# A change to a kernel

A Trainium2 kernel in raw Bass. Each change is traced through the code before it is run; then its result is given, and at the end why.

## The inputs

From the reference program:

~~~python
D_MODEL = 1024
BATCH = 1
SEQ = 256
DEPTH = 2
MEM_LEN = 256
HEAD_DIM = 64
MIX_WIDTH = 2 * D_MODEL
SSD_WIDTH = MIX_WIDTH // 2
RWKV_WIDTH = MIX_WIDTH - SSD_WIDTH
SSD_HEADS = SSD_WIDTH // HEAD_DIM
SSD_GROUPS = 2
SSD_STATE = 128
SSD_CONV = 4
SSD_CHUNK = 128
SSD_XBC = SSD_WIDTH + 2 * SSD_GROUPS * SSD_STATE
SSD_IN = SSD_WIDTH + SSD_XBC + SSD_HEADS
RWKV_HEADS = RWKV_WIDTH // HEAD_DIM
RWKV_DECAY_LORA = 64
RWKV_ICLR_LORA = 64
RWKV_GATE_LORA = 128
RWKV_IN = 3 * RWKV_WIDTH + RWKV_DECAY_LORA + RWKV_ICLR_LORA + RWKV_GATE_LORA
EVEN_IN = SSD_IN + RWKV_IN
MOBA_HEADS = D_MODEL // HEAD_DIM
MOBA_BLOCK = 256
MOBA_TOPK = 3
MOBA_QBLOCK = 128
XATTN_HEADS = 4
XATTN_HEAD_DIM = D_MODEL // XATTN_HEADS
FFN_RAW = -(-8 * D_MODEL // 3)
FFN_HIDDEN = -(-FFN_RAW // 256) * 256
N_EVEN = (DEPTH + 1) // 2
N_ODD = DEPTH // 2
DEEPNORM_ALPHA = (2 * DEPTH) ** 0.25
DEEPNORM_BETA = (8 * DEPTH) ** -0.25
LN_EPS = 1e-5
RMS_EPS = 1e-5
RWKV_LNX_EPS = 64e-5
GRID_W = 64
def setup_inputs(seed=0):
    out = dict(first_inputs(seed))
    for name, value in second_inputs(seed + 1).items():
        if name != "x":
            out[name + "_2"] = value
    return out
def setup_inputs(seed=0):
    import zlib
    import numpy as np
    out = dict(_drawn_inputs(seed))
    spreads = {}
    factors = {'ada_b_2': 3.432,
     'norm_mix_2': 6.793,
     'norm_ffn_2': 6.605,
     'conv_b1_2': 8.0,
     'conv_dw_b_2': 8.0,
     'conv_norm_2': 8.0}
    for name, (base, spread) in spreads.items():
        noise = np.random.default_rng([zlib.crc32(name.encode()), seed]).standard_normal(out[name].shape)
        drawn = base * np.exp(spread * noise) if base else spread * noise
        out[name] = jnp.asarray(drawn.astype(out[name].dtype))
    for name, factor in factors.items():
        out[name] = (out[name] * factor).astype(out[name].dtype)
    return out
~~~

## The kernel

This version passes the check below. Parts that the changes do not touch are left out, as marked.

~~~python
import itertools
import math
from contextlib import ExitStack
import numpy as np
import concourse.bass as bass
from concourse import mybir
F32 = mybir.dt.float32
F32R = mybir.dt.float32r
ACT = mybir.ActivationFunctionType
ALU = mybir.AluOpType
AX = mybir.AxisListType
P = 128
D = 1024
DT = D // P
T = 256
C = 128
NC = T // C
HD = 64
NH = D // HD
XBC_T = 12
RW_T = 26
FFN_T = 22
SLOT = 16 * P
RING = 3
# ... lines 25 to 30 stand in the diff
KAPPA = math.exp(-0.5)
CONV_W = 31
PAD = CONV_W // 2
NEG = -1e30
NORM_TILES = 8 * T
VECTORS = [
    ("conv_w", 4 * XBC_T), ("conv_b", XBC_T), ("ssd_d", 8), ("ssd_g", 8), ("mu", RW_T), ("w0", 8),
    ("a0", 8), ("k_k", 8), ("k_a", 8), ("r_k", 8), ("lnx_g", 8), ("lnx_b", 8),
    ("mix_g", 16), ("mix_b", 16), ("xa_g", 16), ("xa_b", 16), ("ffn_g", 16), ("ffn_b", 16),
    ("cond", 16), ("ada_b", 96), ("norm_mix", 16), ("norm_ffn", 16), ("conv_b1", 16),
    ("conv_dw", CONV_W * 8), ("conv_dw_b", 8), ("conv_norm", 8), ("heads", 2), ("decay", 8),
]
VOFF, _o = {}, 0
for _n, _c in VECTORS:
    VOFF[_n] = (_o, _c)
    _o += _c
NVEC = _o
CONSTS = ["ident", "ones", "ones_model", "ones_half", "head_sum", "head_mean", "upper_strict", "upper",
          "lev0"] + [f"lev{k}" for k in range(1, 7)] + ["swap", "cond_sum"]
COFF = {n: i * P for i, n in enumerate(CONSTS)}
def shape_constants():
    s, t = np.arange(P)[:, None], np.arange(P)[None, :]
    out = {"ident": s == t, "ones": np.ones((P, P)), "ones_model": np.full((P, P), 1 / D),
           "ones_half": np.full((P, P), 1 / 512), "head_sum": s // HD == t // HD,
           "head_mean": (s // HD == t // HD) / HD, "upper_strict": s < t, "upper": s <= t}
    for k in range(7):
        b = 1 << k
        lev = (s // (2 * b) == t // (2 * b)) & (s % (2 * b) < b) & (t % (2 * b) >= b)
        out[f"lev{k}"] = lev
    out["cond_sum"] = (s % 32 == t) & (t < 2)
    out["swap"] = np.where(s == t + 64, -1.0, 0.0) + np.where(t == s + 64, 1.0, 0.0)
    return np.concatenate([out[n].astype(np.float32) for n in CONSTS], axis=1)
def attention_masks():
    q = np.arange(P)[:, None, None] + P * np.arange(2)[None, :, None]
    k = np.arange(T)[None, None, :]
    return np.where(k <= q, 0.0, NEG).astype(np.float32).reshape(P, 2 * T)
def retention_constants():
    m, t = np.arange(T)[:, None], np.arange(T)[None, :]
    fwd = np.concatenate([t + T - m, np.abs(t - m)])
    bwd = np.concatenate([T - t + m, np.abs(t - m)])
    seen_f, seen_b = (m <= t), (m >= t)
    def tiles(a):
        return a.reshape(-1, P, T).transpose(1, 0, 2).reshape(P, -1)
    dist = np.concatenate([tiles(fwd), tiles(bwd), tiles(seen_f), tiles(seen_b)], axis=1)
    inv = (np.float32(10000.0) ** (-np.arange(64, dtype=np.float32) / np.float32(64))).astype(np.float32)
    tok = np.arange(T)
    tabs = []
    for pos in (tok // 64, tok % 64):
        ang = (pos[None, :].astype(np.float32) * inv[:, None]).astype(np.float32)
        ang = np.concatenate([ang, ang], axis=0)
        tabs += [np.cos(ang), np.sin(ang)]
    order = [tabs[0], tabs[2], tabs[1], tabs[3]]
    return dist.astype(np.float32), np.concatenate(order, axis=1).astype(np.float32)
class Matrix:
    def __init__(self, name, slabs, kt=8, mo=2, row0=0):
        self.name, self.slabs, self.kt, self.mo, self.row0 = name, slabs, kt, mo, row0
        self.size = kt * mo * P
        self.share = -(-kt * mo // PARTS)
    def blocks(self, part):
        return range(self.share * part, min(self.share * part + self.share, self.kt * self.mo))
    def words(self, part):
        b = self.blocks(part)
        return b.start * P, b.stop * P
SIDE = 12
EPS_AT = {EPS5: 0, EPS6: 1}
IN_ORDER = [("xbc", 0), ("z", 0), ("xbc", 1), ("z", 1), ("xbc", 2), ("z", 2), ("xbc", 3), ("z", 3), ("xbc", 4), ("xbc", 5),
            ("rw", 12)] + [("rw", r) for r in range(12)]
M_IN = Matrix("w_in", len(IN_ORDER))
M_ADA = Matrix("w_ada", 48)
M_MIXA, M_MIXB = Matrix("w_mix0", 4), Matrix("w_mix0", 4, row0=4)
M_XQ, M_XO = ([Matrix(f"{w}{l}", 4) for l in range(2)] for w in ("w_xq", "w_xo"))
M_KV = [[Matrix("w_kv0", n, row0=r) for r, n in ((0, 4), (4, 4))], [Matrix("w_kv1", n, row0=r) for r, n in ((0, 3), (3, 1), (4, 1), (5, 3))]]
M_W13 = [Matrix(f"w13_{l}", 22) for l in range(2)]
M_W2 = [Matrix(f"w2_{l}", 16, 11, 1) for l in range(2)]
M_Q, M_K, M_V = (Matrix("w_qkv", 4, row0=4 * i) for i in range(3))
M_AOUT = Matrix("w_aout", 4)
M_C1, M_C2 = Matrix("w_c1", 8), Matrix("w_c2", 4)
M_GU0 = [Matrix("gu_0", 11, row0=11 * i) for i in range(2)]
M_DOWN0 = [Matrix("down_0", 8, 11, 1, row0=8 * i) for i in range(2)]
M_RQ, M_RK, M_RV, M_RG = (Matrix("w_ret", n, row0=r) for n, r in ((4, 0), (4, 4), (8, 8), (8, 16)))
M_ROUT = Matrix("w_rout", 8, 16, 1)
M_GU1, M_DOWN1 = Matrix("gu_1", 22), Matrix("down_1", 16, 11, 1)
class Marks:
# ... lines 114 to 116 left out
    def sem(self, group):
        if group not in self.sems:
            self.sems[group] = self.ctx.enter_context(self.nc.semaphore(group))
# ... lines 120 to 132 left out
    def prev(self, group):
        return self.sem(group), self.count[group]
# ... lines 135 to 148 left out
class Kernel:
    def __init__(self, nc, ctx, dram, out, marks):
        self.nc, self.ctx, self.dram, self.out, self.m = nc, ctx, dram, out, marks
        self.pe, self.act, self.dve, self.pool, self.sp = nc.tensor, nc.scalar, nc.vector, nc.gpsimd, nc.sync
        self.names = 0
        self.top = BASE
        self.vec = self.new("vectors", NVEC)
        self.con = self.new("constants", P * len(CONSTS))
        self.X = self.new("x", DT * T)
        self.ring = [self.new(f"ring{i}", SLOT) for i in range(RING)]
        self.piece_hi = [self.new(f"piece_hi{i}", PIECE, F32R) for i in range(PIECES)]
        self.piece_lo = [self.new(f"piece_lo{i}", PIECE, F32R) for i in range(PIECES)]
        self.mods = self.new("mods", 2 * 48 * 2)
        self.eps = self.new("eps", 8)
        self.cond32 = self.new("cond_columns", DT * 32)
        self.psum = ctx.enter_context(nc.psum_tensor("psum", [P, 8, 512], F32))
        self.norm_at = self.top
        self.norm_tiles, self.rstd, self.gains = self.new("norm_tiles", NORM_TILES), self.new("rstd", 2 * T), self.new("gains", 4 * 16)
        self.first_free = self.top
        self.order, self.rounded, self.unrounded, self.cut, self.fetched = [], [], {}, {}, 0
        self.hi_at = self.lo_at = 0
    def place(self, name, words, where, dt=F32):
        self.names += 1
        self.top = where + (words + 7) // 8 * 8
        assert self.top <= SBUF, (name, self.top)
        return self.nc.alloc_sbuf_tensor_at(f"{name}_{self.names}", [P, words], dt, offset=4 * where)
    def new(self, name, words, dt=F32):
        return self.place(name, words, self.top, dt)
    def split(self, name, words):
        return Split(self.new(name + "_hi", words, F32R), self.new(name + "_lo", words, F32R))
    def vv(self, name, lo=0, n=None):
        o, c = VOFF[name]
        return self.vec[:, o + lo:o + (c if n is None else lo + n)]
    def cc(self, name):
        return self.con[:, COFF[name]:COFF[name] + P]
    def bank(self, i, lo=0, n=512):
        return self.psum[:, i, lo:lo + n]
    def banks(self, i, n):
        return self.psum[:, i:i + n, :].rearrange("p b n -> p (b n)")
class Split:
    def __init__(self, hi, lo):
        self.hi, self.lo = hi, lo
    def __getitem__(self, sl):
        return self.hi[:, sl], self.lo[:, sl]
class Linear:
    def __init__(self, k, name, m, x, n, kind="feature", halves=1, out_by="act", freed=(), ready=None, bank0=0, depth=None, behind_of=None):
        self.behind_of = [f"{behind_of}.out{r}" for r in range(4)] if isinstance(behind_of, str) else behind_of
        self.k, self.name, self.m, self.x, self.n, self.kind = k, name, m, x, n, kind
        self.halves, self.out_by, self.freed, self.ready, self.bank0 = halves, out_by, freed, ready, bank0
        self.nb = max(1, (m.mo * n + 511) // 512)
        self.depth = depth or (4 if halves == 1 else 2) // self.nb
        self.results = m.slabs // halves
        self.behind = None
        self.first = len(k.rounded)
        self.by_tiles = bool(ready) and len(ready) > 1 and m.kt == DT and m.mo == 2
        if self.by_tiles:
            k.cut[len(k.order)] = (0, 2, 1, 3)
        k.rounded += range(len(k.order), len(k.order) + m.slabs)
        k.order += [(m, j) for j in range(m.slabs)]
    def parts_from(self, kk):
        step = self.m.kt // len(self.ready) if self.ready and self.halves == 1 else DT
        return self.ready[kk // step:kk // step + 1] if self.ready and kk % step == 0 else []
    def bank(self, j):
        return self.bank0 + j // self.halves % self.depth * self.nb
    def result(self, j):
        b, n = self.bank(j), self.m.mo * self.n
        return self.k.psum[:, b, 0:n] if self.nb == 1 else self.k.banks(b, self.nb)
    def last_piece(self, j):
        return PARTS * (self.first + j + 1)
def sp_weights(k):
    sp, m = k.sp, k.m
    place = {s: i for i, s in enumerate(k.rounded)}
    for s, (w, j) in enumerate(k.order):
        if s >= RING:
            if s - RING in place:
                sp.wait_ge(m.sem("piece_lo"), PARTS * (place[s - RING] + 1))
            else:
                sp.wait_ge(*m.at(k.unrounded[s - RING]))
        sp.dma_start(k.ring[s % RING][:, 0:w.size], k.dram[w.name][w.row0 + j, :, :]).then_inc(*m.up(f"slot_full{s % RING}", by=16))
def slot_full(k, s):
    return k.m.sem(f"slot_full{s % RING}"), 16 * (s // RING + 1)
# ... lines 230 to 238 stand in the diff
            act.wait_ge(*slot_full(k, s))
        if p >= PIECES:
            act.wait_ge(m.sem("piece_used"), p - PIECES + 1)
        act.activation(k.piece_hi[p % PIECES][:, 0:hi - lo], k.ring[s % RING][:, lo:hi], ACT.Copy).then_inc(*m.up("piece_hi"))
        k.hi_at += 1
def act_round(k, slab):
    act_piece(k, PARTS * slab + PARTS - 1)
def ahead(k, slab):
    nxt = slab + 1
# ... lines 248 to 254 stand in the diff
        dve.tensor_tensor(k.piece_lo[p % PIECES][:, 0:hi - lo], k.ring[s % RING][:, lo:hi],
                          k.piece_hi[p % PIECES][:, 0:hi - lo].bitcast(F32), ALU.subtract).then_inc(*m.up("piece_lo"))
        k.lo_at += 1
def dve_rest(k, slab):
    dve_piece(k, PARTS * slab + PARTS - 1)
def mm3(pe, out, a, c, start, stop):
    for q, (l, r) in enumerate(((a[0], c[0]), (a[0], c[1]), (a[1], c[0]))):
        ins = pe.matmul(out, l, r, start=start and q == 0, stop=stop and q == 2)
    return ins
def pe_piece(k, L, j, part):
    pe, w, n, x = k.pe, L.m, L.n, L.x
    p = (PARTS * (L.first + j) + part) % PIECES
    hi, lo = k.piece_hi[p], k.piece_lo[p]
    b0, kpart = L.bank(j), j % L.halves
    if L.kind == "feature":
        for t in w.blocks(part):
            mt, kk = t // w.kt, t % w.kt
            out = k.psum[:, b0 + mt * n // 512, mt * n % 512:mt * n % 512 + n]
            c = (t - w.blocks(part).start) * P
            if j == 0 and mt == 0:
                after(k, pe, *L.parts_from(kk))
            ins = mm3(pe, out, (hi[:, c:c + P], lo[:, c:c + P]), x(kk + kpart * w.kt), kpart == 0 and kk == 0,
                      kpart == L.halves - 1 and kk == w.kt - 1)
    else:
        for tt in range(n // P):
            out = k.psum[:, b0 + tt // 2, tt % 2 * 256:tt % 2 * 256 + 256]
            for kk in range(DT // PARTS):
                xk = tuple(a[:, tt * P:tt * P + P] for a in x(DT // PARTS * part + kk))
                ins = mm3(pe, out, xk, (hi[:, kk * 256:kk * 256 + 256], lo[:, kk * 256:kk * 256 + 256]),
                          part == 0 and kk == 0 and tt % 2 == 0, part == PARTS - 1 and kk == DT // PARTS - 1 and tt % 2 == 1)
    return ins
def pe_tiles(k, L, half):
    pe, n = k.pe, L.n
    for kk in range(4 * half, 4 * half + 4):
        after(k, pe, *L.parts_from(kk))
        for mt in range(2):
            p = (PARTS * L.first + 2 * half + mt) % PIECES
            c = kk % 4 * P
            out = k.psum[:, L.bank(0) + mt * n // 512, mt * n % 512:mt * n % 512 + n]
            first, last = (True, True) if L.nb == 2 else (mt == 0, mt == 1)
            ins = mm3(pe, out, (k.piece_hi[p][:, c:c + P], k.piece_lo[p][:, c:c + P]), L.x(kk), kk == 0 and first, kk == DT - 1 and last)
    return ins
def pe_slab(k, L, j, ops=iter(())):
    pe, m = k.pe, k.m
    by = 2 if j == 0 and L.by_tiles else 1
    for part in range(0, PARTS, by):
        p = PARTS * (L.first + j) + part
        pe.wait_ge(m.sem("piece_lo"), p + by)
        if part == 0 and j % L.halves == 0:
            r = j // L.halves
            if r == 0:
                for label in L.freed:
                    pe.wait_ge(*m.at(label))
            if r >= L.depth:
                pe.wait_ge(*m.at(f"{L.name}.out{r - L.depth}"))
            elif L.behind_of:
                pe.wait_ge(*m.at(L.behind_of[r]))
        ins = pe_tiles(k, L, part // 2) if by == 2 else pe_piece(k, L, j, part)
        ins.then_inc(*m.up("piece_used", by=by))
        next(ops, None)
def pe_warm(k, n, bank=7):
    for _ in range(n):
        k.pe.matmul(k.bank(bank), k.cc("ident"), k.con[:, 0:512], start=True, stop=True)
def pe_linear(k, L):
    for j in range(L.m.slabs):
        pe_slab(k, L, j)
        if L.behind and j % L.halves == L.halves - 1:
            L.behind.pe_behind(j // L.halves)
    k.m.name(f"{L.name}.multiplied", "piece_used")
def act_linear(k, L, take=None, ops=iter(())):
    for j in range(L.m.slabs):
        for part in range(PARTS):
            act_piece(k, PARTS * ahead(k, L.first + j) + part)
            next(ops, None)
        if take and j % L.halves == L.halves - 1:
            k.act.wait_ge(k.m.sem("piece_used"), L.last_piece(j))
            take(j // L.halves, L.result(j))
        if L.behind and j % L.halves == L.halves - 1:
            L.behind.act_behind(j // L.halves)
def dve_linear(k, L, take=None):
# ... lines 335 to 354 left out
class Start:
# ... lines 356 to 377 left out
    def dve(self):
# ... lines 379 to 387 left out
        dve.wait_ge(*m.prev("start_dve"))
        dve.wait_ge(*m.at("silu_cond"))
        dve.tensor_copy(tiles(k.cond32[:, :], 32)[:, :, 0:2], tiles(self.scond[:, :], 2)).then_inc(*m.up("start_dve", "cond32"))
class Ssd:
# ... lines 392 to 496 left out
    def dve_slot(self, slot):
        k, m, dve = self.k, self.k.m, self.k.dve
        d16 = self.d16
        def chain():
            dve.wait_ge(*m.prev("ssd_dve"))
# ... lines 502 to 561 left out
    def dve_convolve(self, t):
# ... lines 563 to 567 left out
        for w in range(4):
# ... lines 569 to 571 left out
            else:
                dve.wait_ge(*m.prev("conv_dve"))
# ... lines 574 to 576 left out
    def dve_differences(self, n, a, c, g):
# ... lines 578 to 580 left out
        if g == 0:
            dve.wait_ge(*m.prev("ssd_dve"))
            dve.tensor_copy(dT[:, :], k.psum[:, 2, 0:32]).then_inc(*m.up("ssd_dve"))
        dve.tensor_tensor(self.cb[n % 2][:, :], k.bank(2, 32, C), k.cc("upper"), ALU.mult).then_inc(*m.up("ssd_dve", f"ssd.cb{n}"))
        dve.wait_ge(*m.prev("ssd_dve"))
# ... lines 586 to 592 left out
        dve.wait_ge(*m.prev("ssd_dve"))
# ... lines 594 to 645 left out
    def dve_tail(self):
# ... lines 647 to 653 left out
        dve.wait_ge(*m.prev("ssd_dve"))
# ... lines 655 to 771 left out
def in_turn(*parts):
    left = list(parts)
    while left:
# ... lines 775 to 794 left out
class Rwkv:
# ... lines 796 to 831 left out
    def dve_scans(self, tt):
        k, m, dve = self.k, self.k.m, self.k.dve
        for t in tt:
# ... lines 835 to 837 left out
            ins.then_inc(*m.up("rwkv_dve"))
# ... lines 839 to 848 left out
    def act_prepare(self):
# ... lines 850 to 857 left out
        act.wait_ge(*m.prev("rwkv_act"))
# ... lines 859 to 862 left out
    def pool_prepare(self):
# ... lines 864 to 866 left out
        pool.wait_ge(*m.prev("rwkv_pool"))
        pool.tensor_tensor(tiles(self.AK[:, :], T), tiles(self.AK[:, :], T), cols(k.vv("k_a"), T), ALU.mult).then_inc(*m.up("rwkv_pool", "rwkv.ak"))
    def dve_prepare(self):
        k, m, dve = self.k, self.k.m, self.k.dve
        def chain():
            dve.wait_ge(*m.prev("rwkv_dve"))
        after(k, dve, "shifted", "ssd.end_in")
        dve.tensor_tensor(tiles(self.KK[:, :], T), tiles(self.Kr, T), cols(k.vv("k_k"), T), ALU.mult).then_inc(*m.up("rwkv_dve", "rwkv.kk_raw"))
# ... lines 875 to 877 left out
        dve.tensor_copy(self.edge[:, 0:16], q3[:, :, C // 2 - 1]).then_inc(*m.up("rwkv_dve"))
        dve.wait_ge(*k.m.at("rwkv.kk_norm"))
        dve.tensor_scalar(self.SQ[:, :], k.banks(0, 4), 1e-24, None, ALU.max).then_inc(*m.up("rwkv_dve", "rwkv.kk_max"))
        for t in range(DT):
# ... lines 882 to 884 left out
            dve.tensor_tensor(two, two, cols(self.edge[:, 2 * t:2 * t + 2], C), ALU.subtract).then_inc(*m.up("rwkv_dve", f"rwkv.cs{t}"))
        chain()
        e3 = self.edge[:, :].rearrange("p (w t c) -> p w t c", w=2, c=2)
        dve.tensor_tensor(e3[:, 1, :, 0], q3.rearrange("p (t c) n -> p t c n", c=2)[:, :, 0, C - 1], e3[:, 0, :, 1], ALU.add).then_inc(*m.up("rwkv_dve"))
        after(k, dve, "rwkv.kk_inv", "rwkv.ak")
        for t in range(DT):
            kk, bv, kr = (tile_of(a, t) for a in (self.KK, self.BV, self.Kr))
            dve.tensor_tensor(kk, kk, tile_of(self.SQ, t), ALU.mult).then_inc(*m.up("rwkv_dve"))
            dve.scalar_tensor_tensor(kr, tile_of(self.AK, t), 1.0, kr, ALU.add, ALU.mult)
            chain()
            dve.tensor_tensor(bv, bv, kk, ALU.mult).then_inc(*m.up("rwkv_dve", f"rwkv.prepared{t}"))
# ... lines 896 to 1014 left out
    def dve_pairs(self, w):
# ... lines 1016 to 1020 left out
        for q in range(w.p, DT, 2):
            cs, rr, kr, bv, kk = (tile_of(a, q) for a in (self.CS, self.Rr, self.Kr, self.BV, self.KK))
            dve.wait_ge(*m.prev("rwkv_dve"))
            dve.tensor_tensor(DE, cs, tile_of(self.SG, q), ALU.subtract).then_inc(*m.up("rwkv_dve", f"rw{q}.de_in"))
# ... lines 1025 to 1029 left out
            dve.scalar_tensor_tensor(w.ar4[:, :, 0, :], tiles(kk, C), -1.0, tiles(DE, C), ALU.mult, ALU.mult).then_inc(*m.up("rwkv_dve", f"rw{q}.aa"))
            yield
            dve.wait_ge(*m.at(f"rw{q}.gb_p"))
            dve.tensor_tensor(tiles(w.GB[:, :], 256), two, rows(up2, 4), ALU.mult).then_inc(*m.up("rwkv_dve", f"rw{q}.gb"))
            dve.wait_ge(*m.prev("rwkv_dve"))
            dve.tensor_tensor(t4, w.gb4[:, :, 0, :], rows(k.cc("lev0"), 4), ALU.mult).then_inc(*m.up("rwkv_dve"))
            dve.wait_ge(*m.prev("rwkv_dve"))
            dve.tensor_tensor(t4, t4, rows(k.cc("ident"), 4), ALU.add).then_inc(*m.up("rwkv_dve", f"rw{q}.xt0"))
            yield
            dve.wait_ge(*m.at(f"rw{q}.gk_p"))
            dve.tensor_tensor(tiles(w.GK[:, :], 256), two, rows(up2, 4), ALU.mult).then_inc(*m.up("rwkv_dve", f"rw{q}.gk"))
            dve.scalar_tensor_tensor(kk, rr, k.vv("r_k", q, 1), kr, ALU.mult, ALU.mult).then_inc(*m.up("rwkv_dve", f"rw{q}.rk"))
            yield
            yield
            for lev in range(1, 7):
                yield
                if lev < 6:
                    dve.wait_ge(*m.at(f"rw{q}.q{lev}"))
                    dve.tensor_tensor(w.XI[:, :], w.XI[:, :], k.bank(w.L1), ALU.add).then_inc(*m.up("rwkv_dve", f"rw{q}.x{lev}"))
                dve.wait_ge(*m.at(f"rw{q}.qt{lev}"))
                dve.tensor_tensor(w.XT[:, :], w.XT[:, :], k.bank(w.L2), ALU.add).then_inc(*m.up("rwkv_dve", f"rw{q}.xt{lev}"))
                yield
            for c in range(NC):
# ... lines 1053 to 1055 left out
                if c == 0:
                    after(k, dve, f"rw{q}.st_p", "rwkv.fac")
                    dve.scalar_tensor_tensor(w.ST, k.bank(w.L2, 0, P), self.fac[:, q:q + 1], k.cc("head_sum"), ALU.mult, ALU.mult).then_inc(*m.up("rwkv_dve", f"rw{q}.st"))
# ... lines 1059 to 1062 left out
                ins.then_inc(*m.up("rwkv_dve", f"rw{q}.y{c}"))
                yield
            dve.wait_ge(*m.at(f"rw{q}.bonus_p"))
            dve.tensor_tensor(kk, tile_of(self.Vr, q), k.bank(w.L0, 0, T), ALU.mult).then_inc(*m.up("rwkv_dve", f"rw{q}.bonus"))
# ... lines 1067 to 1094 left out
    def dve_loop(self):
        in_turn(self.dve_pairs(self.pairs[0]), self.skewed(self.dve_pairs(self.pairs[1])), in_row(self.ssd.dve_tail(), self.ada.dve()))
        self.k.m.name("rwkv.loop.dve", "rwkv_dve")
    def pool_loop(self):
        in_turn(self.pool_pairs(self.pairs[0]), self.skewed(self.pool_pairs(self.pairs[1])))
        self.k.m.name("rwkv.loop.pool", "rwkv_pool")
    HALVES = (range(0, 4), range(4, 8))
    def pe_finish(self):
        k, m, pe, st = self.k, self.k.m, self.k.pe, self.st
        after(k, pe, "rwkv.loop.dve", "rwkv.loop.act")
        for h in range(2):
            self.heads_of(self.CS, h, f"rwkv.ym{h}")
        pe_warm(k, 2, 3)
        pe_slab(k, self.A, 0)
        for h in range(2):
            pe.wait_ge(*m.at(f"rwkv.y_sq{h}"))
            self.heads_of(self.SG, h, f"rwkv.yv{h}")
        pe_slab(k, self.A, 1)
        pe_slab(k, self.A, 2)
        after(k, pe, "load.g2", "rwkv.y_ln1")
        for kk in range(DT):
            ins = pe.matmul(k.bank(4 + kk // 2, kk % 2 * T, T), st.g2[:, kk * P:kk * P + P], self.gl, start=True, stop=True)
        ins.then_inc(*m.up("rwkv_pe", "rwkv.g"))
        pe_slab(k, self.A, 3)
        pe.wait_ge(*m.at("mixa.out0"))
        pe_warm(k, 4, 0)
    def heads_of(self, src, h, label):
        k = self.k
        for kk in self.HALVES[h]:
            ins = k.pe.matmul(k.bank(4 + kk // 2, kk % 2 * T, T), k.cc("head_mean"), tile_of(src, kk), start=True, stop=True)
        ins.then_inc(*k.m.up("rwkv_pe", label))
    def act_finish(self):
        k, m, act, st = self.k, self.k.m, self.k.act, self.st
        after(k, act, "ssd.end", "rwkv.loop.pe", "rwkv.loop.dve", "rwkv.loop.pool")
        act.activation(self.msA.hi[:, :], st.mix[:, :], ACT.Copy).then_inc(*m.up("rwkv_act", "rwkv.ms_hi"))
        act_round(k, self.A.first)
        for h in range(2):
            w = slice(h * 4 * T, h * 4 * T + 4 * T)
            act.wait_ge(*m.at(f"rwkv.y_c{h}"))
            act.activation(self.SG[:, w], self.CS[:, w], ACT.Square).then_inc(*m.up("rwkv_act", f"rwkv.y_sq{h}"))
        act_round(k, self.A.first + 1)
        for h in range(2):
            w = slice(h * 4 * T, h * 4 * T + 4 * T)
            act.wait_ge(*m.at(f"rwkv.yv{h}"))
            act.activation(self.BV[:, w], k.banks(4 + 2 * h, 2), ACT.Ln, bias=k.eps[:, 4:5]).then_inc(*m.up("rwkv_act", f"rwkv.y_ln{h}"))
        act.wait_ge(*m.prev("rwkv_act"))
        for h in range(2):
            w = slice(h * 4 * T, h * 4 * T + 4 * T)
            act.activation(self.BV[:, w], self.BV[:, w], ACT.Exp, scale=-0.5).then_inc(*m.up("rwkv_act", f"rwkv.y_r{h}"))
        act_round(k, self.A.first + 2)
        act_round(k, self.A.first + 3)
        for t in range(DT):
            if t == 4:
                act_round(k, self.A.first + 4)
            act.wait_ge(*m.at(f"rwkv.y{t}"))
            act.activation(tile_of(self.msB.hi, t), tile_of(self.CS, t), ACT.Copy).then_inc(*m.up("rwkv_act", f"rwkv.hi{t}"))
    def dve_finish(self):
        k, m, dve, st = self.k, self.k.m, self.k.dve, self.st
        first = self.A.first
        def take(r):
            dve.wait_ge(m.sem("piece_used"), self.A.last_piece(r))
            xs = at(k.X, r, 2 * T)
            dve.scalar_tensor_tensor(xs, xs, ALPHA, self.A.result(r), ALU.mult, ALU.add).then_inc(*m.up("out_dve", f"mixa.out{r}"))
        after(k, dve, "rwkv.loop.pe", "rwkv.loop.act", "rwkv.loop.pool", "rwkv.ms_hi")
        dve.tensor_tensor(self.msA.lo[:, :], st.mix[:, :], self.msA.hi[:, :].bitcast(F32), ALU.subtract).then_inc(*m.up("rwkv_dve", "rwkv.ms_lo"))
        for h in range(2):
            w = slice(h * 4 * T, h * 4 * T + 4 * T)
            dve.wait_ge(*k.m.at(f"rwkv.ym{h}"))
            dve.tensor_tensor(self.CS[:, w], self.CS[:, w], k.banks(4 + 2 * h, 2), ALU.subtract).then_inc(*m.up("rwkv_dve", f"rwkv.y_c{h}"))
        dve_rest(k, first)
        for t in range(DT):
            kk = tile_of(self.KK, t)
            dve.tensor_scalar(kk, kk, k.vv("lnx_b", t, 1), None, ALU.add).then_inc(*m.up("rwkv_dve"))
        dve_rest(k, first + 1)
        take(0)
        for t in range(DT):
            y = tile_of(self.CS, t)
            dve.wait_ge(*k.m.at(f"rwkv.y_r{t // 4}"))
            dve.tensor_tensor(y, y, tile_of(self.BV, t), ALU.mult).then_inc(*m.up("rwkv_dve"))
            dve.wait_ge(*m.prev("rwkv_dve"))
            dve.scalar_tensor_tensor(y, y, k.vv("lnx_g", t, 1), tile_of(self.KK, t), ALU.mult, ALU.add).then_inc(*m.up("rwkv_dve"))
# ... lines 1176 to 1181 stand in the diff
            dve.tensor_tensor(y, y, k.bank(4 + t // 2, t % 2 * T, T), ALU.mult).then_inc(*m.up("rwkv_dve", f"rwkv.y{t}"))
            if t % 2:
                dve_piece(k, PARTS * (first + 3) + t // 2)
        take(2)
        for t in range(DT):
            dve.wait_ge(*k.m.at(f"rwkv.hi{t}"))
            dve.tensor_tensor(tile_of(self.msB.lo, t), tile_of(self.CS, t), tile_of(self.msB.hi, t).bitcast(F32), ALU.subtract).then_inc(*m.up("rwkv_dve", f"rwkv.lo{t}"))
            if t >= 4:
                dve_piece(k, PARTS * (first + 4) + t - 4)
        take(3)
class Residual:
    def __init__(self, k, name, m, x, halves=1, freed=(), ready=None, base=(), alpha=ALPHA, behind_of=None):
        self.k, self.base, self.alpha = k, base, alpha
        self.L = Linear(k, name, m, x, T, halves=halves, out_by="dve", freed=freed, ready=ready, behind_of=behind_of)
    def pe(self):
        pe_linear(self.k, self.L)
    def act(self, beside=None):
        k, L = self.k, self.L
        act_round(k, L.first)
        for j in range(L.m.slabs):
            act_round(k, ahead(k, L.first + j))
            if beside and j == 1:
                beside()
            if L.behind and j % L.halves == L.halves - 1:
                L.behind.act_behind(j // L.halves)
    def dve(self, beside=None):
        k, m, dve, L = self.k, self.k.m, self.k.dve, self.L
        dve_rest(k, L.first)
        after(k, dve, *self.base)
        def take(r, res):
            if beside and r == 1:
                beside()
            xs = at(k.X, r, L.m.mo * T)
            dve.scalar_tensor_tensor(xs, xs, self.alpha, res, ALU.mult, ALU.add).then_inc(*m.up("out_dve", f"{L.name}.out{r}"))
            m.name(f"{L.name}.sum{r}", "out_dve")
        dve_linear(k, L, take)
        m.name(f"{L.name}.done", "out_dve")
class Norm:
    def __init__(self, k, name, n, eps, split, src, gain, shift, streams=1, centre=False, source=None, groups=None, dst=None,
                 silu=False, bank=5, squared=None, sq_n=None):
        self.k, self.name, self.n, self.eps, self.split, self.src = k, name, n, eps, split, src
        self.gain, self.shift, self.streams, self.centre, self.dst, self.silu = gain, shift, streams, centre, dst, silu
        self.source, self.bank = source, bank
        self.squared, self.sq_n = squared or src, sq_n or n
        if source:
            per = source.m.mo
            groups = [(range(g * per, g * per + per), f"{source.name}.sum{g}") for g in range(DT // per)]
            source.behind = self
        self.groups = groups
        two = 2 * T // n
        self.units = [(range(u * two, u * two + two), f"{name}.c{u}") for u in range(DT // two)] if centre else groups
        self.done_behind = len(groups) - (1 if centre else 2) if source else 0
        self.ready = [f"{name}.lo{t}" for t in range(DT)] if split else None
        self.between = []
    def slot(self, t, n):
        o = t * n % NORM_TILES
        return self.k.norm_tiles[:, o:o + n]
    def slots(self, ts, n):
        o = ts.start * n % NORM_TILES
        return self.k.norm_tiles[:, o:o + len(ts) * n]
    def pe_mean(self, g):
        k, (ts, *written) = self.k, self.groups[g]
        after(k, k.pe, *written)
        for i, t in enumerate(ts):
            ins = k.pe.matmul(k.bank(4, 0, self.n), k.cc("ones_model"), self.src(t), start=g == 0 and i == 0,
                              stop=g == len(self.groups) - 1 and i == len(ts) - 1)
        ins.then_inc(*k.m.up("norm_pe", f"{self.name}.mean{g}"))
    def pe_var(self, u):
        k, (ts, _) = self.k, self.units[u]
        k.pe.wait_ge(*k.m.at(f"{self.name}.sq{u}"))
        lo = self.n - self.sq_n
        for t in ts:
            ins = k.pe.matmul(k.bank(self.bank, lo, self.sq_n), k.cc("ones_model"), self.slot(t, self.sq_n), start=t == 0, stop=t == DT - 1)
        ins.then_inc(*k.m.up("norm_pe", f"{self.name}.var{u}"))
    def act_square(self, u):
        k, m, (ts, written) = self.k, self.k.m, self.units[u]
        after(k, k.act, written)
        back = NORM_TILES // self.sq_n
        if ts.start >= back:
            k.act.wait_ge(*m.at(f"{self.name}.var{(ts[-1] - back) // len(ts)}"))
# ... lines 1262 to 1327 left out
    def act_high(self, t):
# ... lines 1329 to 1331 left out
        if self.silu:
            act.activation(self.dst(t), self.slot(t, n), ACT.Silu).then_inc(*m.up("norm_act", f"{nm}.y{t}"))
            act.wait_ge(*m.prev("norm_act"))
# ... lines 1335 to 1438 left out
class CrossAttention:
# ... lines 1440 to 1443 left out
        self.S, self.PT, self.st = k.new("probs", 8 * T), k.new("probs_t", 8 * T), k.new("stats", 16)
# ... lines 1445 to 1545 left out
    def dve_max(self, h):
# ... lines 1547 to 1550 left out
        dve.wait_ge(*m.prev("att_dve"))
        dve.tensor_scalar(mx, mx, -256 ** -0.5, None, ALU.mult).then_inc(*m.up("att_dve", f"{nm}.mx{h}"))
    def dve_divide(self, h):
# ... lines 1554 to 1557 left out
        dve.wait_ge(*m.prev("att_dve"))
# ... lines 1559 to 1594 left out
class Moba:
# ... lines 1596 to 1600 left out
        self.S, self.PT = ([k.new(f"{n}{i}", 2 * self.W) for i in range(4)] for n in ("probs", "probs_t"))
# ... lines 1602 to 1732 left out
    def dve_max(self, i):
# ... lines 1734 to 1739 left out
        dve.wait_ge(*m.prev("att_dve"))
        for qt in range(2):
            dve.tensor_reduce(self.maxima(i, qt), s[:, :, qt * P:P + 2 * qt * P], AX.X, ALU.max).then_inc(*m.up("att_dve"))
        dve.wait_ge(*m.prev("att_dve"))
        mx = self.st[:, 8 * i:8 * i + 4]
        dve.tensor_scalar(mx, mx, -HD ** -0.5, None, ALU.mult).then_inc(*m.up("att_dve", f"mo{i}.mx"))
    def dve_divide(self, i):
# ... lines 1747 to 1750 left out
        dve.wait_ge(*m.prev("att_dve"))
# ... lines 1752 to 1794 left out
def dve_gains(k):
    dve, m = k.dve, k.m
    for layer in range(2):
        for i, (gain, part) in enumerate((("norm_mix", 0), ("norm_ffn", 3))):
            g = k.gains[:, 16 * (2 * layer + i):16 * (2 * layer + i) + 16]
            dve.tensor_scalar(g, mod(k, layer, part + 1), 1.0, None, ALU.add).then_inc(*m.up("norm_dve"))
            dve.wait_ge(*m.prev("norm_dve"))
# ... lines 1802 to 1805 left out
class Gated:
# ... lines 1807 to 1814 left out
    def dve(self):
# ... lines 1816 to 1819 left out
        def take(r, res):
            g = k.mods[:, self.layer * 96 + self.part * 16 + r * 2 * mo:self.layer * 96 + self.part * 16 + (r + 1) * 2 * mo]
            if r:
                dve.wait_ge(*m.prev("out_dve"))
            dve.tensor_tensor(tiles(tm, T), tiles(res, T), cols(g, T), ALU.mult).then_inc(*m.up("out_dve", f"{L.name}.out{r}"))
            dve.wait_ge(*m.prev("out_dve"))
# ... lines 1826 to 1846 left out
class Conv:
# ... lines 1848 to 1923 left out
    def dve_taps(self):
        k, m, dve = self.k, self.k.m, self.k.dve
        for part in self.of_dve:
# ... lines 1927 to 1933 left out
            for t in range(1, CONV_W):
                dve.wait_ge(*m.prev("conv_dve"))
# ... lines 1936 to 1963 left out
class Retention:
# ... lines 1965 to 2071 left out
    def act_beside(self, slot):
# ... lines 2073 to 2086 left out
        if slot in (9, 11, 13, 15):
# ... lines 2088 to 2091 left out
            act.wait_ge(*m.prev("ret_act"))
# ... lines 2093 to 2130 left out
    def dve_beside(self, slot):
        k, m, dve = self.k, self.k.m, self.k.dve
        w_, x = self.w_, k.vv("decay")
        def chain():
            dve.wait_ge(*m.prev("ret_dve"))
# ... lines 2136 to 2180 left out
    def dve_turn(self, step, what, dst):
# ... lines 2182 to 2185 left out
        for i in range(2):
# ... lines 2187 to 2194 left out
            else:
                dve.wait_ge(*m.prev("ret_dve"))
# ... lines 2197 to 2200 left out
    def dve_weights(self, h):
# ... lines 2202 to 2207 left out
        dve.wait_ge(*m.prev("ret_dve"))
# ... lines 2209 to 2213 left out
        dve.wait_ge(*m.prev("ret_dve"))
# ... lines 2215 to 2474 left out
~~~

## The check

Each version is built for the chip and then run in the instruction-level simulator with its race detector on. The run must end, and the outputs must be finite and agree with the reference within bounds. A version can fail by a data race, a semaphore race, a deadlock, NaN or inf, wrong values, a read of memory that it has not written, or a refusal by the build. The simulator fills memory that was never written with NaN and refuses most reads of bytes that still belong to an earlier tile.

## Change 1, to the kernel above

~~~diff
--- before.py
+++ after.py
@@ -25,6 +25,7 @@
 PARTS = 4
 PIECE = 4 * P
 PIECES = 6
+LEAD = PIECES - PARTS
 BASE, SBUF = 4160, 57344
 ALPHA = 4.0 ** 0.25
 EPS5, EPS6, LNX_EPS = 1e-5, 1e-6, 64e-5
@@ -230,9 +231,14 @@
 def words_of(k, p):
     s = k.rounded[p // PARTS]
     return k.order[s][0].words(k.cut.get(s, range(PARTS))[p % PARTS])
+def led(k, upto):
+    last = upto // PARTS
+    while last + 1 < len(k.rounded) and PARTS * last + PARTS <= upto + LEAD and k.rounded[last + 1] == k.rounded[last] + 1:
+        last += 1
+    return min(upto + LEAD, PARTS * last + PARTS - 1)
 def act_piece(k, upto):
     act, m = k.act, k.m
-    while k.hi_at < min(upto + 1, PARTS * len(k.rounded)):
+    while k.hi_at <= led(k, upto):
         p, s = k.hi_at, k.rounded[k.hi_at // PARTS]
         lo, hi = words_of(k, p)
         if p % PARTS == 0:
@@ -248,7 +254,7 @@
     return nxt if nxt < len(k.rounded) and k.rounded[nxt] == k.rounded[slab] + 1 else slab
 def dve_piece(k, upto):
     dve, m = k.dve, k.m
-    while k.lo_at < min(upto + 1, PARTS * len(k.rounded)):
+    while k.lo_at <= led(k, upto):
         p, s = k.lo_at, k.rounded[k.lo_at // PARTS]
         lo, hi = words_of(k, p)
         dve.wait_ge(m.sem("piece_hi"), p + 1)
@@ -1176,6 +1182,7 @@
             if t % 2:
                 dve_piece(k, PARTS * (first + 2) + t // 2)
         take(1)
+        dve.wait_ge(*m.prev("rwkv_dve"))
         dve.wait_ge(*k.m.at("rwkv.g"))
         for t in range(DT):
             y = tile_of(self.CS, t)
~~~

### Trace

1. The hunks.
- Hunk 1 adds `LEAD = PIECES - PARTS` = 6 - 4 = 2.
- Hunk 2 adds `led(k, upto)`, which reads `k.rounded`. The bound of `act_piece` becomes `k.hi_at <= led(k, upto)`. This touches `piece_hi`, `ring`, and the semaphores `piece_hi`, `piece_used` and `slot_full`.
- Hunk 3 gives `dve_piece` the same bound. This touches `piece_lo`.
- Hunk 4 adds `dve.wait_ge(*m.prev("rwkv_dve"))` between `take(1)` and the wait on `rwkv.g`.

2. `led` by hand, slab f with contiguous followers.
- upto=4f: 4f+4 <= 4f+2 is false, so the result is min(4f+2, 4f+3) = 4f+2.
- upto=4f+3: 4f+4 <= 4f+5 holds, so last=f+1 and the result is 4f+5.
- A gap at f+1 caps the result at 4f+3.
- On the final slab `last + 1 < len` fails, so the cap is 4len-1.
- The old clamp to `PARTS * len(k.rounded)` is gone. An upto of 4len or more would index past `k.rounded`. `ahead` never returns such a slab, and `first + 4` in `act_finish` is followed by a further matrix if the mix has its second half. The callers in `dve_linear` are left out.

3. Is a piece buffer overwritten early? ACT waits `piece_used >= p - PIECES + 1`. Piece 6 waits for 1, so piece 0 has been multiplied. Piece 4f+5 waits for 4f. DVE writes `piece_lo[p % 6]` after `piece_hi >= p + 1`, and that increment follows the ACT wait. Both buffers stay covered.

4. Are ring slots safe? SP reloads slab s after `piece_lo >= PARTS * (place[s - RING] + 1)`. Every lo piece of s-3 follows its hi piece, so both readers are finished. Leading into slab f+2 needs slab f-1 rounded, which is earlier work. If f-1 is an unrounded slab, its label lies in left-out code.

5. Can `act_linear` lock? At slab j, part 3, the last piece is 4(f+j+1)+5 and needs `piece_used` 4(f+j+1), all of slab j. The following `take` waits for that same number. PE on slab j needs lo pieces already rounded and `out{r - depth}`, taken earlier. No cycle there. `Residual.act` calls `act_round(ahead(...))` with the same maximum.

6. `act_finish` against `pe_finish`, A.first=f.
- `act_round(f)` reaches 4f+5, needing earlier slabs used.
- `act_round(f+1)` reaches 4f+9 and needs 4f+4, slab 0. PE reaches it after `rwkv.ym`, with lo pieces from `dve_rest(first)`. ACT issued both squares before this wait, so `rwkv.yv` is not blocked.
- `act_round(f+2)` needs slab 1. The last of its lo pieces come from `dve_rest(first + 1)`, whose lead needs hi 4f+9, already made.
- `act_round(f+3)` needs slab 2. At t=7 DVE reaches 4f+13 and ACT's third call made exactly 4f+13.
- `act_round(f+4)` at t=4 needs 4f+16, slab 3. DVE finishes rounding it in the `rwkv.y` loop, which does not wait for `rwkv.hi`. Its lead to 4f+17 is made by `act_round(f+3)`.
- The last DVE loop at t=7 reaches 4f+21, made by `act_round(f+4)`.
No cycle.

7. Does the lead remove an implied order? Before, lo piece 4f+11 followed the t=7 update of `y`. PE slab 2 waited for it before `rwkv.g`, so that wait also covered the update. Now t=5 already reaches 4f+11, so `rwkv.g` can be met before the t=7 write of `CS` is complete. The Trainium skill's VectorE page says DRAIN does not make a same-engine read-after-write safe. The new `prev("rwkv_dve")` wait covers every update, and all its increments are already issued, so it cannot block. Closed by hunk 4.

8. The neighbouring reads. `KK` gets `lnx_b` and is read after `prev("rwkv_dve")` in the y loop. `msB.lo` reads `CS` after `rwkv.hi{t}`, which follows `rwkv.y{t}`. `msA.lo` precedes `dve_rest(first)`. If ADA's slabs are the unrounded ones before A, the gap cap stops an earlier lead into A. That order is not printed.

9. Interleaved generators: `act_linear` calls `next(ops)` after each piece. Slot s now needs piece s multiplied; before, it needed s-2. A PE op in slot s-1 waiting for an ACT op of slot s would lock. The same holds for data orders that rested on piece timing in the SSD, convolution and retention code. Those bodies are left out, so this is a residual risk.

10. Weighing. The bound 4(f+j+1) equals what `take` already waits for, and the one printed order that the lead breaks is restored. The riskiest access is the `CS` read after `take(1)`, closed by the added wait. The remainder is a hidden same-engine race or a slot lock. The forecast is a pass, with moderate confidence.

Verdict before the run: it passes the check (chance of passing: 66 in 100).

### Result

The version passed the check. It also gave the right result on a Trainium2 chip.

## Why change 1 passed

A near version failed with a data race:

~~~text
RaceCondition: Single-core race (core 0)
READ(cum_55_103) without proper synchronization with prior op WRITE(cum_55_103) which is DVE instruction #600, but this READ is only synchronized with DVE instructions through #599.
[cut]
~~~

From that version to this one:

~~~diff
--- before.py
+++ after.py
@@ -1183,4 +1183,5 @@
                 dve_piece(k, PARTS * (first + 2) + t // 2)
         take(1)
+        dve.wait_ge(*m.prev("rwkv_dve"))
         dve.wait_ge(*k.m.at("rwkv.g"))
         for t in range(DT):
~~~

The easiest place to break was the hand-over from the `lnx_g` update of `CS` to the gate product in `dve_finish`. Without the lead, the t=7 call made lo piece 4f+11 (f is `A.first`) after the last update. PE waited for that piece in `pe_slab(k, self.A, 2)` before it incremented `rwkv.g`, so that wait also covered the update.

With `LEAD` = 2, the t=3 call, with upto 4f+9, already makes 4f+11. The t=7 call makes only 4f+13, which slab 2 does not need. `take(1)` waits for 4f+8 used pieces, also too early.

The updates of t=0 to 6 stay covered by the next tile's `prev` wait. The t=7 `scalar_tensor_tensor` has none after it. The near version differs only by lacking `dve.wait_ge(*m.prev("rwkv_dve"))`. Its message has a read synchronized with DVE instructions through #599 but not with the write #600; #600 is likely that t=7 update, and the cut reader likely tile 7 of the gate product. The added wait asks for that update's own increment.

The ordering comes from the code. That queue order does not make a same-engine read-after-write safe comes from the skill's VectorE page and agrees with the message.

The trace in hindsight. The forecast was right. Step 7 decided it and named the real cause: the lead takes away the cover that slab 2's lo piece gave the last `CS` update.

One detail in step 7 is off: "Now t=5 already reaches 4f+11". The t=3 call has upto 4f+9 and reaches 4f+11; t=5 has upto 4f+10 and reaches 4f+12. The conclusion stands.

The figures of steps 2, 3, 5 and 6 recount correctly, as does step 9's shift from piece s-2 to piece s. The pass settles, for the simulator, step 9's doubt about a slot lock or a hidden timing dependence, and step 2's about callers past the last slab. Steps 2, 4, 8 and 9 left points to code not printed.

To carry over. When a change makes an engine produce pieces earlier in its queue, list the later waits that were met only through those pieces, and check that the last write before each same-engine read is still covered by a wait or an explicit drain.
